# A change to a kernel

A Trainium2 kernel in raw Bass. Each change is traced through the code before it is run; then its result is given, and at the end why.

## The inputs

From the reference program:

~~~python
D_MODEL = 1024
BATCH = 1
SEQ = 256
DEPTH = 2
GRID_W = 64
CTX_LEN = 256
N_MIXERS = 4
HEAD_DIM = 64
ATTN_SCALE = HEAD_DIM ** -0.5
ROPE_THETA = 10000.0
NORM_EPS = 1e-6
Q_BLOCK = 128
N_MOD = 6
DA_HEADS = D_MODEL // (2 * HEAD_DIM)
NA_HEADS = D_MODEL // HEAD_DIM
NA_ROWS_MAX = 8
NA_COLS = 16
LRU_WIDTH = D_MODEL
LRU_BLOCK = 256
LRU_BLOCKS = LRU_WIDTH // LRU_BLOCK
LRU_CONV = 4
LRU_C = 8.0
GQA_Q_HEADS = D_MODEL // HEAD_DIM
GQA_KV_HEADS = GQA_Q_HEADS // 4
D_FF = 4 * D_MODEL
N_FOX = 6
N_DSA = 5
N_SB = 5
N_IDX_HEADS = 8
IDX_DIM = 64
TOPK_MAX = 256
N_MEM = 256
N_CA_HEADS = 4
CA_HEAD_DIM = 128
D_FF_2 = 2816
N_BRANCH = 3
HALF_STEP = 0.5
FGATE_BIAS_OFFSET = 3.0
FOX_W = N_FOX * HEAD_DIM
DSA_W = N_DSA * HEAD_DIM
SB_W = N_SB * HEAD_DIM
CA_W = N_CA_HEADS * CA_HEAD_DIM
IN_SPLITS = (3 * FOX_W, N_FOX, 3 * DSA_W, N_IDX_HEADS * IDX_DIM, IDX_DIM, N_IDX_HEADS, 3 * SB_W, N_BRANCH * D_MODEL)
_drawn_inputs = setup_inputs
def setup_inputs(seed=0):
    out = dict(first_inputs(seed))
    for name, value in second_inputs(seed + 1).items():
        if name != "x":
            out[name + "_2"] = value
    return out
def setup_inputs(seed=0):
    import zlib
    import numpy as np
    out = dict(_drawn_inputs(seed))
    spreads = {}
    factors = {'norm1_g': 6.374,
     'norm2_g': 3.005,
     'a_q_norm_g': 8.0,
     'a_k_norm_g': 8.0,
     'a_lambda_q1': 4.54,
     'a_lambda_k1': 5.833,
     'a_lambda_q2': 4.504,
     'a_lambda_k2': 5.464,
     'a_subln_g': 5.749,
     'b_q_norm_g': 8.0,
     'b_k_norm_g': 8.0,
     'b_rpb': 8.0,
     'ffn1_norm_2': 4.157,
     'mix_norm_2': 2.883,
     'b_fgate_2': 49.704,
     'ca_norm_2': 8.0,
     'mem_norm_2': 8.0,
     'ffn2_norm_2': 5.457,
     'final_norm_2': 7.895}
    for name, (base, spread) in spreads.items():
        noise = np.random.default_rng([zlib.crc32(name.encode()), seed]).standard_normal(out[name].shape)
        drawn = base * np.exp(spread * noise) if base else spread * noise
        out[name] = jnp.asarray(drawn.astype(out[name].dtype))
    for name, factor in factors.items():
        out[name] = (out[name] * factor).astype(out[name].dtype)
    return out
~~~

## The kernel

This version passes the check below. Parts that the changes do not touch are left out, as marked.

~~~python
import math
from contextlib import ExitStack
import numpy as np
import concourse.bass as bass
from concourse import mybir
F32 = mybir.dt.float32
F32R = mybir.dt.float32r
I32 = mybir.dt.int32
ALU = mybir.AluOpType
ACT = mybir.ActivationFunctionType
AXIS = mybir.AxisListType
P = 128
D = 1024
KT = D // P
S = 256
CTX = slice(0, S)
LAT = slice(S, 2 * S)
ALL = slice(0, 2 * S)
DEPTH = 2
# ... lines 20 to 51 left out
RING = 3
SPLIT = 2
# ... lines 54 to 69 left out
def constant_pack():
    parts = []
    def put(name, a):
        full = np.zeros((P, a.shape[1]), np.float32)
# ... lines 74 to 119 left out
class Pool:
    def __init__(self, banks, full, free):
        self.banks, self.full, self.free = banks, full, free
        self.n, self.emptied, self.where, self.otherwise = 0, 0, {}, set()
# ... lines 124 to 128 left out
    def take(self, key):
        assert key not in self.where, key
        t = self.where[key] = self.n
        self.n += 1
        at = self.following()
        self.order.append(at)
        self.left_out = 0
        self.last[at] = t
        return self.banks[at]
    def taken_by(self, key):
        return self.banks[self.order[self.where[key]]]
    def taken_at(self, key):
        return self.banks[self.order[self.where[key]]]
    def taken(self):
        return self.last.get(self.following(), -1) + 1
    def nth(self, key):
        return self.where[key] + 1
    def bank(self, key):
        t = self.where[key]
# ... lines 148 to 152 left out
    def emptied_otherwise(self, key):
        self.otherwise.add(self.where[key])
# ... lines 155 to 157 left out
    def more(self, sem, n=1):
        self.count[sem.name] = self.count.get(sem.name, 0) + n
        return self.count[sem.name]
# ... lines 161 to 195 left out
def modulation_step(i):
    places = (0, 1, 3, 5, 6)
    n = QK_MOD + i // 8 * 5 + (places.index(i % 8) if i % 8 in places else -99)
# ... lines 199 to 201 left out
MOD_FOLDED = {0: 1, 18: 2, 34: 3}
MOD_ADDED = {2: 1, 23: 2, 36: 3}
def modulation_group(n):
    return next((g, n - first) for g, (first, count) in enumerate(MOD_GROUPS) if first <= n < first + count)
# ... lines 206 to 212 stand in the diff
    with ctx:
        start = (nc.sbuf_base + 31) // 32 * 32
        here, where = [start], {}
        ctx.enter_context(nc.sbuf_tensor("arena", [P, ARENA // 4], F32))
        def over(name, shape, at, dt=F32):
            where[name] = at
            return nc.alloc_sbuf_tensor_at(name, shape, dt, offset=at)
        def place(name, shape, dt=F32):
            t = over(name, shape, here[0], dt)
            here[0] += (4 * int(np.prod(shape[1:])) + 31) // 32 * 32
            assert here[0] <= start + ARENA, name
            return t
        sems = {}
        def sem(name):
            sems[name] = ctx.enter_context(nc.semaphore(name))
            return sems[name]
# ... lines 229 to 234 stand in the diff
        HID1h = over("HID1h", [P, 2, CHUNK, 2 * S], where["BIG"], F32R)
        HID1l = over("HID1l", [P, 2, CHUNK, 2 * S], where["BIG"] + 4 * 2 * CHUNK * 2 * S, F32R)
        HID2 = over("HID2", [P, 2, FF2 // P, S], where["BIG"], F32R)
        HID2h, HID2l = HID2[:, 0, :, :], HID2[:, 1, :, :]
        ring = place("ring", [P, RING, SLOT])
        Wh = place("Wh", [P, SPLIT, SLOT], F32R)
        Wl = place("Wl", [P, SPLIT, SLOT], F32R)
        con = place("con", [P, CONST_W])
        cols = place("cols", [P, N_ROWS])
        MOD = place("MOD", [P, DEPTH, N_MOD * KT, 2])
        AM = place("AM", [P, 2, KT, 2])
        gq = place("gq", [P, 6])
        lamt = place("lamt", [P, 8])
        bfg = place("bfg", [P, DEPTH, N_FOX])
        RS = place("RS", [P, 2 * S])
        RM = place("RM", [P, S])
        XQ = place("XQ", [P, 2, 2 * S])
        T12 = place("T12", [P, 2, S])
        T1, T2 = T12[:, 0, :], T12[:, 1, :]
        NT = T12[:, :, :].rearrange("p a b -> p (a b)")
        Lb = place("Lb", [P, 4, 512])
        Pb = place("Pb", [P, 6, 512])
        PT = place("PT", [P, 2, 512])
        TMP = place("TMP", [P, 2, 512])
        SQ = place("SQ", [P, 2, 512])
        RQ = place("RQ", [P, 2, 512])
        mx = place("mx", [P, 2, 4])
        nm = place("nm", [P, 2, 2])
        rs = place("rs", [P, 3, 2])
        rr = place("rr", [P, 3, 2])
        scalars = where["Lb"] + 4 * 2 * 512
        lsum = over("lsum", [P, 3, 2, 4], scalars)
        osum = over("osum", [P, 3, 4], scalars + 96)
        omean = over("omean", [P, 2, 4], scalars + 160)
        oroot = over("oroot", [P, 2, 4], scalars + 192)
        otmp = over("otmp", [P, 4], scalars + 224)
        score = XQ
        nkeep = RQ[:, 1, :].rearrange("p (t k) -> p t k", k=S)
        work = RQ[:, 0, 0:S]
        top8 = place("top8", [P, 8])
        wix = place("wix", [P, 2, N_IDX])
        fg = place("fg", [P, 2, N_FOX])
        fgw = place("fgw", [P, 2, P])
        fga = place("fga", [P, 2, N_FOX])
        def squares(k):
            return Pb[:, k, :] if k < 6 else Lb[:, k - 6, :]
# ... lines 281 to 290 left out
        posi = over("posi", [P, S], where["BIG"] + 4 * 12032, I32)
# ... lines 292 to 297 left out
        bias = [BIG[:, 2048:4096], BIG[:, 12288:14336], HTf[:, 4:8, :], Oa[:, 4:8, :]]
# ... lines 299 to 318 left out
        def quarter(t, j):
            return t[:, j // 2, j % 2 * S:(j % 2 + 1) * S]
# ... lines 321 to 333 left out
        X_AT, MEM_AT = 8, 0
# ... lines 335 to 340 left out
        v_full, v_free = sem("v_full"), sem("v_free")
        A, V = Pool(pa, a_full, a_free), Pool(pv, v_full, v_free)
# ... lines 343 to 369 left out
        sum_ready = sem("sum_ready")
# ... lines 371 to 398 left out
        ch_rounded = sem("ch_rounded")
        cl_ready = sem("cl_ready")
        ix_used = sem("ix_used")
        ch_ready = sem("ch_ready")
# ... lines 403 to 408 stand in the diff
        m_ready = sem("m_ready")
        m_two = sem("m_two")
        z_log = sem("z_log")
        z_one = sem("z_one")
# ... lines 413 to 462 left out
        def ffn_weights(gu, down):
            w = gu.rearrange("(t p) (s n) -> p t s n", p=P, s=2)
# ... lines 465 to 470 left out
        def head_out(w, heads, last=slice(0, HEAD)):
            full = heads // 2
# ... lines 473 to 557 left out
        for name, key in (("norm1", "norm1_g"), ("norm2", "norm2_g"), ("bmod", "b_mod"), ("ffn1", "ffn1_norm_2"),
                          ("mix", "mix_norm_2"), ("ca", "ca_norm_2"), ("mem", "mem_norm_2"), ("ffn2", "ffn2_norm_2"),
                          ("subln", "a_subln_g")):
            put_rows(name, I[key].rearrange("l (k p) -> (l k) p", p=P))
        put_rows("final", I["final_norm_2"].rearrange("(k p) -> k p", p=P))
        for name, key in (("aq", "a_q_norm_g"), ("ak", "a_k_norm_g"), ("bq", "b_q_norm_g"), ("bk", "b_k_norm_g")):
# ... lines 564 to 572 left out
        def _(pe):
            seen = Seen()
            state = {"block": 0, "raw": 0, "split": 0, "used": 0}
            def mm(o, lhsT, rhs, start, stop, full=None):
                m = nc.tensor.matmul(o, lhsT=lhsT, rhs=rhs, start=start, stop=stop)
                if full is not None:
                    m.then_inc(full, 1)
            def turn(o, x, full=None):
                m = nc.tensor.transpose(o, x, C("ident"))
                if full is not None:
                    m.then_inc(full, 1)
# ... lines 584 to 603 left out
            def group3(pool, key, o, pairs, ready=False):
                if pool.taken():
                    pe.wait_ge(pool.free, pool.taken())
                bank = pool.take(key)
                for i, (a, b) in enumerate(pairs):
                    if ready:
                        pe.wait_ge(lo_ready, seen.more(lo_ready))
                    m = passes(o(bank), a, b, i == 0, i == len(pairs) - 1)
                m.then_inc(pool.full, 1)
            def group(pool, key, o, pairs):
                if pool.taken():
                    pe.wait_ge(pool.free, pool.taken())
# ... lines 616 to 623 left out
            def hx(k):
                return quarter(HTh, X_AT + k), quarter(HTl, X_AT + k)
            def quarters(at, rows=lambda k: slice(0, P)):
                return lambda k: (quarter(HTh, at(k))[rows(k), :], quarter(HTl, at(k))[rows(k), :])
            def linear(pool, key, n0, offsets, x, N, ready=False, rows=lambda k: slice(0, P), tile_ready=lo_ready,
# ... lines 629 to 631 left out
                def weight(k, c, m=P):
                    return wh[rows(k), k, c:c + m], wl[rows(k), k, c:c + m]
# ... lines 634 to 641 left out
            def side_by_side(keys, N, tiles, weight, x, tile_ready=lo_ready, between=lambda k: None):
                banks = []
                for pool, key in keys:
                    if pool.taken():
                        pe.wait_ge(pool.free, pool.taken())
                    banks.append(pool.take(key))
                for k in range(tiles):
# ... lines 649 to 651 left out
                    for j, (pool, key) in enumerate(keys):
                        m = passes(banks[j][:, 0:N], weight(k, j), x(k), k == 0, k == tiles - 1)
                        if k == tiles - 1:
                            m.then_inc(pool.full, 1)
# ... lines 656 to 659 left out
            def values_half(keys, toks, n, r, between={}):
                wh, wl = split_slot()
                for t, (pool, key) in enumerate(keys):
                    if t in between:
                        between[t]()
                    if r == 0:
                        if pool.taken():
                            pe.wait_ge(pool.free, pool.taken())
# ... lines 668 to 678 left out
                    if r:
                        m.then_inc(pool.full, 1)
# ... lines 681 to 690 left out
            def norm(key, tcols):
                N = tcols.stop - tcols.start
                if key in POOLED:
                    group(A, key, lambda b: b[:, 0:N],
                          [(C("ones")[:, 0:P], squares(0)[:, 0:N],
                            lambda: pe.wait_ge(sum_ready, seen.more(sum_ready, KT - 2))),
                           (C("ones")[:, 0:P], squares(KT - 1)[:, 0:N],
                            lambda: pe.wait_ge(sq_ready, seen.more(sq_ready, KT)))])
                else:
                    group(A, key, lambda b: b[:, 0:N],
                          [(C("ones")[:, 0:P], squares(k)[:, 0:N], lambda: pe.wait_ge(sq_ready, seen.more(sq_ready)))
# ... lines 702 to 713 left out
            def turn_rows(key, rows):
# ... lines 715 to 718 left out
                m.then_inc(v_full, 1)
# ... lines 720 to 876 left out
            def first_layer(i):
# ... lines 878 to 883 left out
                for j in range(order + 2):
                    if j < order:
# ... lines 886 to 890 left out
                        def weight(k, f):
                            return wh[:, k, f * P:(f + 1) * P], wl[:, k, f * P:(f + 1) * P]
# ... lines 893 to 920 left out
                if i == 0:
                    pe.wait_ge(q_ready, seen.more(q_ready, order))
                    todo = units("diff")
                    for pool, key in value_tiles(i, 1)[-2:]:
                        pe.wait_ge(pool.free, pool.nth(key))
# ... lines 926 to 934 left out
                    N, tc = 512, ALL
# ... lines 936 to 939 left out
                else:
                    pe.wait_ge(qn_ready, seen.more(qn_ready, order))
                    for pool, key in value_tiles(i, 1)[-2:]:
                        pe.wait_ge(pool.free, pool.nth(key))
                    near_attention(("att", i))
                    pe.wait_ge(v_free, V.nth((("att", i), "O", len(NEAR_STEPS) - 1)))
                    N, tc = S, LAT
                    src = quarters(lambda k: O_AT["near"] + k)
                for n in range(4):
                    if n == 0 and i == 0:
                        linear(V, ("o", i), 0, (0, P), src, N, True, tile_ready=None, between=head_done)
                    else:
                        linear(V, ("o", i), 2 * n, (0, P), src, N)
# ... lines 953 to 955 left out
                norm(("n2", i), tc)
                for c in range(FF1 // P // CHUNK + 1):
                    if i == DEPTH - 1 and c == MEMORY_CHUNK:
                        pe.wait_ge(mem_in, 16)
                        turn_in("m", memtok, 2)
                    if i == DEPTH - 1 and c == MEMORY_CHUNK + 1:
                        norm(("nm",), CTX)
                    if c < FF1 // P // CHUNK:
                        for j in range(0, CHUNK, 2):
                            linear(A, ("up", i), c * CHUNK + j, (0, P), ht(tc), N, c == 0 and j == 0)
                    if c:
                        pe.wait_ge(lo_ready, seen.more(lo_ready, CHUNK))
                        hid = (c - 1) % 2
                        for half in range(2):
                            linear(V, ("dn", i, c - 1), 4 * half, (0, P, 2 * P, 3 * P),
                                   lambda k: (HID1h[:, hid, k, 0:N], HID1l[:, hid, k, 0:N]), N)
            def ffn(l, which):
                tag = ("f", l, which)
                for j in range(FF2 // P):
                    wh, wl = split_slot()
                    keys = [(V, (tag, "g", j)), (V, (tag, "u", j))]
                    def weight(k, s):
                        return wh[:, k, s * P:(s + 1) * P], wl[:, k, s * P:(s + 1) * P]
                    if j == 0:
# ... lines 980 to 986 stand in the diff
                half = FF2 // P // 2
                for n in range(KT):
                    if V.taken():
                        pe.wait_ge(v_free, V.taken())
                    b = V.take(((tag, "dn"), n))
                    for r in range(2):
# ... lines 993 to 1005 left out
                        else:
                            m.then_inc(v_full, 1)
                            used(V, ((tag, "dn"), n))
            def section_pairs(tag, after):
                for j, (offsets, wide) in enumerate((((0, P), (P, P)), ((0, LAST_Q), (LAST_Q, P)), ((0, P), (P, P)))):
                    linear(A, (tag, "qk"), 2 * j, offsets, hx, S, wide=wide)
# ... lines 1012 to 1018 left out
            def mixer(l):
                pe.wait_ge(const_late, 16)
                norm(("mix", l), LAT)
# ... lines 1022 to 1025 left out
                def index(block_):
                    u = INDEXED[block_]
                    t, heads = INDEX_BANKS[u]
                    nk = P * (t + 1)
                    if A.taken():
                        pe.wait_ge(a_free, A.taken())
                    b = A.take(("ix", l, u))
                    for j, h in enumerate(heads):
                        mm(b[:, j * nk:(j + 1) * nk], IQ[sub(h), h // 2, t * P:(t + 1) * P], IK[sub(h), 0, 0:nk],
                           True, True, a_full if h == heads[-1] else None)
                def index_weights():
# ... lines 1037 to 1039 left out
                    b = V.take(("iw", l))
# ... lines 1041 to 1043 left out
                    m.then_inc(v_full, 1)
                for n in range(2):
                    linear(A, (("iq", l), "qk"), 2 * n, (0, P), hx, S, n == 0)
                turned(1)
                wh, wl = split_slot()
                group3(A, (("ik", l), 0), lambda b: b[:, 0:S], [((wh[:, k, 0:P], wl[:, k, 0:P]), hx(k)) for k in range(KT)])
# ... lines 1050 to 1197 left out
        def _(act):
            seen = Seen()
            steps = [0]
            def step(ins):
                steps[0] += 1
                ins.then_inc(act_step, 1)
                act.wait_ge(act_step, steps[0])
            qn_base = [0]
            prepared = [0]
            def prepare(parts=(0, 1)):
# ... lines 1208 to 1212 left out
                if parts[0] == 0:
                    act.wait_ge(w_ready[i % RING], loaded(i))
                    if p >= SPLIT:
                        full, value = done[splits[p - SPLIT]]
                        act.wait_ge(full, value)
# ... lines 1218 to 1221 left out
            def rounded(hi, t):
                act.wait_ge(t_ready, seen.more(t_ready))
                nc.scalar.activation(hi, t, ACT.Copy).then_inc(hi_ready, 1)
            def square(k, tcols, source):
                act.wait_ge(v_free, V.nth(source))
                nc.scalar.activation(squares(k)[:, 0:tcols.stop - tcols.start], XT[:, k, tcols], ACT.Square).then_inc(sq_ready, 1)
# ... lines 1228 to 1253 left out
            def norm(key, tcols, root, shift=None, mean=None, split=False, layer=0, rest=False):
                N = tcols.stop - tcols.start
# ... lines 1256 to 1259 left out
                else:
                    b, r = A.taken_at(key), root[:, 0:N]
                    nc.scalar.activation(r, b[:, 0:N], ACT.Ln, bias=C("eps"), scale=1.0 / D).then_inc(log_ready, 1)
# ... lines 1263 to 1279 left out
            def copy_group(g):
# ... lines 1281 to 1284 left out
                nc.scalar.activation(modtwo[:, g % 2, :], mod_sum[:, 0:256], ACT.Copy).then_inc(mod_copied, 1)
            def copy_folded(g):
# ... lines 1287 to 1291 left out
                nc.scalar.activation(modt[:, g % 2, 0:2 * n], b[:, 0:2 * n], ACT.Copy).then_inc(a_free, 1)
            def diff_attention(tag, todo, also):
                for i in range(HEAD_NORM_STEPS + 3):
# ... lines 1295 to 1324 left out
                    if h is not None:
                        act.wait_ge(a_full, A.nth((tag, "OT", h)))
                        b = A.bank((tag, "OT", h))
                        nc.scalar.activation(HTh[:, h, :], b[:, 0:512], ACT.Copy, scale=gq[:, 4:5]).then_inc(oh_ready, 1)
# ... lines 1329 to 1353 left out
            def first_layer(i):
# ... lines 1355 to 1369 left out
                for j in range(len(tiles) + 1):
                    if i and 1 <= j <= KT:
                        act.wait_ge(ct_ready, j)
                        nc.scalar.activation(HTh[:, j - 1, CTX], TMP[:, (j - 1) % 2, CTX], ACT.Copy).then_inc(ch_rounded, 1)
# ... lines 1374 to 1383 left out
                    if j >= 1:
# ... lines 1385 to 1390 left out
                        inverse_root(RQ[:, (j - 1) % 2, 0:n], XQ[:, (j - 1) % 2, 0:n], b[:, 0:n], HEAD)
# ... lines 1392 to 1402 left out
                if i == 0:
# ... lines 1404 to 1412 left out
                    N, tc = 512, ALL
                else:
                    near_attention(("att", i))
                    N, tc = S, LAT
                for n in range(4):
                    square_block(("o", i), n, 2, tc)
                norm(("n2", i), tc, RS, 3, layer=i, rest=True)
                for c in range(FF1 // P // CHUNK + 1):
                    if i == DEPTH - 1 and c == MEMORY_CHUNK + 1:
                        for k in range(KT):
                            square(k, CTX, ("m", k))
                        norm(("nm",), CTX, RM)
                    if c < FF1 // P // CHUNK:
                        if c >= 2:
                            act.wait_ge(v_full, V.nth((("dn", i, c - 2), KT - 1)))
                        for j in range(CHUNK):
                            copy((("up", i), c * CHUNK + j), XQ[:, j % 2, 0:N], lambda b: b[:, 0:N], 1.0, ACT.Relu)
                            if j % 2:
                                prepare()
                            rounded(HID1h[:, c % 2, j, 0:N], TMP[:, j % 2, 0:N])
                    if c == FF1 // P // CHUNK and i == DEPTH - 1:
# ... lines 1434 to 1440 left out
            def scaled(k):
                rounded(quarter(HTh, X_AT + k), TMP[:, k % 2, 0:S])
# ... lines 1443 to 1448 left out
                        prepare()
            def ffn(l, which):
                tag = ("f", l, which)
                for j in range(FF2 // P):
# ... lines 1453 to 1461 stand in the diff
                if l == 0 and which == 1:
                    act.wait_ge(ang_ok, seen.more(ang_ok))
                    nc.scalar.activation(C("sin"), C("sin"), ACT.Sin).then_inc(rope_ok, 1)
                    nc.scalar.activation(C("cos"), C("cos"), ACT.Sin).then_inc(rope_ok, 1)
                if which == 1 or l == DEPTH - 1:
# ... lines 1467 to 1480 left out
            def index(l, block_):
                u = INDEXED[block_]
                if u >= 2:
                    act.wait_ge(ix_used, l * 2 * N_IDX + sum(len(heads) for _, heads in INDEX_BANKS[:u - 1]))
                copy(("ix", l, u), TMP[:, u % 2, :], lambda b: b[:, 0:512], 1.0, ACT.Relu)
            def pairs_of(key, dst, scale=lambda j: 1.0, func=ACT.Copy, after=lambda j: None):
# ... lines 1487 to 1491 left out
            def section_values(key, dst):
                prepare()
                n = dst.shape[2]
                for t in range(2):
                    act.wait_ge(a_full, A.nth((key, t)))
                    b = A.bank((key, t))
                    if key[0] == "fv":
                        nc.scalar.activation(fga[:, t, :], b[:, n:n + N_FOX], ACT.Copy)
                    nc.scalar.activation(dst[:, t, :], b[:, 0:n], ACT.Copy).then_inc(a_free, 1)
# ... lines 1501 to 1504 left out
            def dsa_section(tag):
                for j, (x, t) in enumerate(pair_tiles(DQ, DK)):
                    if j == 2:
                        act.wait_ge(a_full, A.nth(((tag, "qk"), j)))
                        b = A.bank(((tag, "qk"), j))
                        nc.scalar.activation(x[0:HEAD, t, :], b[0:HEAD, 0:S], ACT.Copy, scale=SCALE)
                        nc.scalar.activation(x[HEAD:LAST_Q, t, :], b[HEAD:LAST_Q, 0:S], ACT.Copy).then_inc(a_free, 1)
# ... lines 1512 to 1515 left out
            def mixer(l):
                norm(("mix", l), LAT, RS, split=True, rest=True)
# ... lines 1518 to 1579 left out
                for n in range(KT):
# ... lines 1581 to 1583 left out
                    nc.scalar.activation(quarter(HTh, M_AT[n]), quarter(TMP, n % 4), ACT.Copy).then_inc(m_hi, 1)
# ... lines 1585 to 1616 left out
            act.wait_ge(v_full, V.nth("cond"))
# ... lines 1618 to 1634 left out
        def _(dve):
# ... lines 1636 to 1638 left out
            def step(ins):
                steps[0] += 1
                ins.then_inc(dve_step, 1)
                dve.wait_ge(dve_step, steps[0])
            def halves(tcols):
                return [x for x in ((CTX, 1), (LAT, 0)) if tcols in (x[0], ALL)]
            def copy_in(key, dst, src, lo=None):
                dve.wait_ge(v_full, V.nth(key))
# ... lines 1647 to 1665 left out
            def rest(hi, lo, t):
                dve.wait_ge(hi_ready, seen.more(hi_ready))
                v.tensor_tensor(lo, t, hi.bitcast(F32), ALU.subtract).then_inc(lo_ready, 1)
# ... lines 1669 to 1722 left out
            def root(key, r, N):
                dve.wait_ge(root_ready, seen.more(root_ready))
                if A.where[key]:
                    dve.wait_ge(a_free, A.where[key])
                x, r, t = A.taken_at(key)[:, 0:N], r[:, 0:N], NT[:, 0:N]
                step(v.scalar_tensor_tensor(t, r, -0.5 / D, r, ALU.mult, ALU.mult))
                v.scalar_tensor_tensor(t, x, D * EPS, t, ALU.add, ALU.mult).then_inc(a_free, 1)
                dve.wait_ge(a_free, A.nth(key))
                step(v.scalar_tensor_tensor(r, t, 1.5, r, ALU.add, ALU.mult))
            def normed(terms, shift):
                for k in range(KT + 1):
# ... lines 1734 to 1737 left out
                    if k:
                        j = k - 1
                        dve.wait_ge(hi_ready, seen.more(hi_ready))
                        for half, _, _ in terms:
                            t, hi = TMP[:, j % 2, half], HTh[:, j, half].bitcast(F32)
# ... lines 1743 to 1760 left out
            def residual_gated(keys, i, gate, tcols, per_block, tiles=range(KT), last=(0, 1)):
                for k in tiles:
                    dve.wait_ge(v_full, V.nth(keys(k)))
# ... lines 1764 to 1771 left out
            def residual(keys, factor, tiles=range(KT), per_block=0):
                for k in tiles:
                    dve.wait_ge(v_full, V.nth(keys(k)))
                    b = V.bank(keys(k))
                    v.scalar_tensor_tensor(XT[:, k, LAT], b[:, 0:S], factor, XT[:, k, LAT],
                                           ALU.mult, ALU.add).then_inc(v_free, 1)
# ... lines 1778 to 1782 left out
            def diff_attention(tag, todo, also):
                for i in range(HEAD_NORM_STEPS + 3):
                    if i < len(todo):
                        n = todo[i][2]
                        dve.wait_ge(v_full, V.nth((tag, "S", i, 1)))
# ... lines 1788 to 1790 left out
                    if 0 <= i - 1 < len(todo):
# ... lines 1792 to 1798 left out
                        v.scalar_tensor_tensor(p0, Pb[:, u % 3 * 2 + 1, 0:n], c, p0, ALU.mult, ALU.add).then_inc(pn_ready, 1)
# ... lines 1800 to 1805 left out
                    if 0 <= i - 3 < len(todo):
# ... lines 1807 to 1809 left out
                        v.tensor_copy(Oa[:, h, t * P:(t + 1) * P], O_BANK[:, 0:P]).then_inc(o_free, 1)
                    h = last_unit(i, 5)
                    if h is not None:
# ... lines 1813 to 1817 left out
                        v.scalar_tensor_tensor(omean[:, h % 2, :], osum[:, h % 3, :], 1.0 / P, otmp[:, :],
                                               ALU.mult, ALU.add).then_inc(om_ready, 1)
                    h = last_unit(i, 7)
                    if h is not None:
# ... lines 1822 to 1825 left out
                        v.scalar_tensor_tensor(r, otmp[:, :], 1.5, r, ALU.add, ALU.mult).then_inc(rn_ready, 1)
                    also(i)
            def attention(tag, todo, mask, scale, o_dst, also=lambda i: None):
                for i in range(len(todo) + 3):
                    if i < len(todo):
                        n = todo[i][2]
                        key = (tag, "S", i)
                        dve.wait_ge(v_full, V.nth(key))
                        b = V.bank(key)
                        v.tensor_tensor_reduce(Lb[:, i % 2 * 2, 0:n], b[:, 0:n], mask(*todo[i]), -scale, -NEG,
                                               ALU.add, ALU.min, nm[:, i % 2, 0:1]).then_inc(v_free, 1)
# ... lines 1837 to 1850 left out
            def near_attention(tag):
                for s in range(len(NEAR_STEPS) + 3):
                    if s < len(NEAR_STEPS):
# ... lines 1854 to 1856 left out
                        for m in range(2):
# ... lines 1858 to 1860 left out
                            dve.wait_ge(v_full, V.nth(key))
# ... lines 1862 to 1864 left out
                            v.tensor_tensor_reduce(Lb[:, at, LAT], b[:, LAT], bias[h // 4][:, t, h % 4, :], -1.0, first,
                                                   ALU.add, ALU.min, nm[:, s % 2, m:m + 1]).then_inc(v_free, 1)
# ... lines 1867 to 1882 left out
            def rotated(x, m, key, cos, sin, wide=()):
                step(v.tensor_tensor(T1[0:m, :], x, cos[0:m, :], ALU.mult))
                dve.wait_ge(v_full, V.nth(key))
# ... lines 1886 to 1894 left out
            def first_layer(i):
# ... lines 1896 to 1905 left out
                else:
                    dve.wait_ge(a_free, A.nth(("n1", i)))
# ... lines 1908 to 1911 left out
                for j in range(len(tiles) + 1):
                    if j < len(tiles):
                        x, c, which = tiles[j]
# ... lines 1915 to 1930 left out
                if i == 0:
# ... lines 1932 to 1941 left out
                    N, tc = 512, ALL
                else:
                    near_attention(("att", i))
                    N, tc = S, LAT
                residual_gated(lambda k: (("o", i), k), i, 2, tc, 2, last=(0,))
                norm_mod(("n2", i), tc, 1, i)
                prepare((1,))
                for c in range(FF1 // P // CHUNK + 1):
                    if i == DEPTH - 1 and c == MEMORY_CHUNK:
                        turn_in("m", 2)
                    if i == DEPTH - 1 and c == MEMORY_CHUNK + 1:
                        root(("nm",), RM, S)
                    if c < FF1 // P // CHUNK:
                        for j in range(CHUNK):
                            key = (("up", i), c * CHUNK + j)
                            t = TMP[:, j % 2, 0:N]
                            dve.wait_ge(a_free, A.nth(key))
                            v.tensor_tensor(t, XQ[:, j % 2, 0:N], XQ[:, j % 2, 0:N], ALU.mult).then_inc(t_ready, 1)
                            if j % 2:
                                prepare()
                            rest(HID1h[:, c % 2, j, 0:N], HID1l[:, c % 2, j, 0:N], t)
                    if c == FF1 // P // CHUNK and i == DEPTH - 1:
# ... lines 1964 to 1971 left out
            def scaled_rest(k):
                rest(quarter(HTh, X_AT + k), quarter(HTl, X_AT + k), TMP[:, k % 2, 0:S])
# ... lines 1974 to 1982 left out
            def ffn(l, which):
                tag = ("f", l, which)
                for j in range(FF2 // P):
                    if j == 0:
# ... lines 1987 to 1998 stand in the diff
                    if j:
                        prepare()
                    rest(HID2h[:, j, :], HID2l[:, j, :], t)
                    if l == 0 and which == 1 and j == 4:
                        angles()
                early = which == 2 and l < DEPTH - 1
                for k in range(KT):
# ... lines 2006 to 2008 left out
                    dve.wait_ge(v_full, V.nth(((tag, "dn"), k)))
                    b = V.bank(((tag, "dn"), k))
                    x = XT[:, k, LAT]
                    step(v.scalar_tensor_tensor(x, b[:, S:2 * S], 0.5, x, ALU.mult, ALU.add))
                    v.scalar_tensor_tensor(x, b[:, 0:S], 0.5, x, ALU.mult, ALU.add).then_inc(v_free, 1)
# ... lines 2014 to 2019 left out
            def search(t, part, parts):
# ... lines 2021 to 2023 left out
                if part == 0:
                    step(v.tensor_tensor(w, score[:, t, 0:n], causal, ALU.add))
# ... lines 2026 to 2031 left out
            def merge(l, br, blocks_=range(2)):
                dve.wait_ge(g_ready, 3 * l + br + 1)
                for n in [4 * c + j for c in blocks_ for j in range(4)]:
                    key = (("br", l, br), n)
                    dve.wait_ge(v_full, V.nth(key))
                    b = V.bank(key)
                    dst = (M[:, n, :], quarter(RQ, n % 4), T12[:, n % 2, :])[br]
# ... lines 2039 to 2041 left out
                    if br == 2:
# ... lines 2043 to 2046 left out
                        v.tensor_tensor(quarter(TMP, n % 4), M[:, n, :], dst, ALU.add).then_inc(t_ready, 1)
                    if n % 4 == 3:
                        prepare()
            def mixer(l):
# ... lines 2051 to 2053 left out
                def index(u):
                    t, heads = INDEX_BANKS[u]
                    nk = P * (t + 1)
                    dve.wait_ge(a_free, A.nth(("ix", l, u)))
                    s = score[:, t, 0:nk]
                    for j, h in enumerate(heads):
                        x = TMP[:, u % 2, j * nk:(j + 1) * nk]
                        if h == 0:
                            ins = v.tensor_scalar(s, x, wix[:, t, h:h + 1], None, ALU.mult)
                        else:
                            ins = v.scalar_tensor_tensor(s, x, wix[:, t, h:h + 1], s, ALU.mult, ALU.add)
                        ins.then_inc(ix_used, 1)
                        dve.wait_ge(ix_used, seen.more(ix_used))
                def index_weights():
                    dve.wait_ge(v_full, V.nth(("iw", l)))
# ... lines 2069 to 2113 left out
                def stick(step_):
# ... lines 2115 to 2124 left out
                    if h is not None:
                        dve.wait_ge(v_full, V.nth(("za", l, h)))
                        b = V.bank(("za", l, h))
                        v.tensor_tensor(ZL[:, h % 4, :], b[:, 0:512], ZL[:, h % 4, :], ALU.add).then_inc(v_free, 1)
                    h = stick_step(step_, 7)
                    if h is not None:
                        r, j = stick_place(h)
                        hi, lo = [quarter(x, j)[r, :] for x in (HTh, HTl)]
# ... lines 2133 to 2165 left out
            def angles():
# ... lines 2167 to 2173 left out
                step(v.tensor_scalar(T1, T1, magic, None, ALU.add))
                step(v.tensor_scalar(T1, T1, -magic, None, ALU.add))
# ... lines 2176 to 2178 left out
                for c in (turn1, turn2, turn3):
                    step(v.scalar_tensor_tensor(T2, T1, -c, T2, ALU.mult, ALU.add))
                lim = 3.1415925
                cos, sin = C("cos"), C("sin")
                step(v.tensor_scalar(cos, T2, pi / 2, None, ALU.add))
                step(v.tensor_scalar(T1, cos, pi, -2 * pi, ALU.is_gt, ALU.mult))
                step(v.tensor_tensor(cos, cos, T1, ALU.add))
# ... lines 2186 to 2188 left out
            for i in range(DEPTH):
                first_layer(i)
            for l in range(DEPTH):
# ... lines 2192 to 2195 left out
            root(("fin",), RS, S)
            for k in range(KT):
                v.scalar_tensor_tensor(HTf[:, k, LAT], XT[:, k, LAT], col("final", k), RS[:, 0:S],
                                       ALU.mult, ALU.mult).then_inc(h_ready, 1)
        @block.gpsimd
        def _(pool):
            def mask_columns(c, n):
                x = bias[c][:, n // 4, n % 4, :]
                nc.gpsimd.tensor_tensor(x, x, C("ncol"), ALU.add).then_inc(bias_ok, 1)
            steps = [0]
            def step(ins):
                steps[0] += 1
                ins.then_inc(pool_step, 1)
                pool.wait_ge(pool_step, steps[0])
            def context_norm():
                r, x, t = RS[:, CTX], PT[:, 1, CTX], PT[:, 0, CTX]
                g = nc.gpsimd
                pool.wait_ge(am_ready, 1)
                pool.wait_ge(a_free, A.nth(("n1", 1)))
                step(g.tensor_tensor(t, r, r, ALU.mult))
                step(g.tensor_tensor(t, t, x, ALU.mult))
                step(g.tensor_scalar(t, t, -0.5, 1.5, ALU.mult, ALU.add))
                step(g.tensor_tensor(r, r, t, ALU.mult))
                for k in range(KT + 1):
                    if k < KT:
# ... lines 2221 to 2224 left out
                        g.tensor_scalar(u, u, AM[:, 0, k, 1:2], MOD[:, 1, k, 1:2], ALU.mult, ALU.add).then_inc(ct_ready, 1)
                    if k:
                        j = k - 1
                        pool.wait_ge(ch_rounded, k)
# ... lines 2229 to 2240 stand in the diff
            nc.gpsimd.memset(fgw[:, :, :], 0.0)
            for tile, p0, n, lo, hi, src in row_loads:
                pool.dma_start(rowt[p0:p0 + n, tile, lo:hi], src).then_inc(rows_in, 16)
            for j, name in enumerate(("a_lambda_q1", "a_lambda_k1", "a_lambda_q2", "a_lambda_k2")):
                pool.dma_start(lamv[:, j, :], spread(I[name], [[1, HEAD]])).then_inc(small_in, 16)
            pool.dma_start(bfg[:, :, :], spread(I["b_fgate_2"], [[N_FOX, DEPTH], [1, N_FOX]])).then_inc(small_in, 16)
            for h in range(DA_HEADS):
                r = oroot[:, h % 2, :]
                pool.wait_ge(rn_ready, h + 1)
# ... lines 2250 to 2255 stand in the diff
            for c in range(2):
                for dst, src in bias_rows(c):
                    pool.dma_start(dst, src).then_inc(bias_in, 16)
                pool.wait_ge(bias_in, (c + 1) * 16 * 16)
# ... lines 2260 to 2267 left out
                    if part == 0:
                        pool.wait_ge(bias_late[c], 16 * 16)
                    for n in range(2 * part, 2 * part + 2):
                        mask_columns(2 + c, n)
# ... lines 2272 to 2279 stand in the diff
                        nc.gpsimd.memset(DQw[other_rows(h), h:4:2, :], 0.0)
                for h in range(2):
                    ins = nc.gpsimd.memset(FQ[other_rows(h), h:N_FOX:2, :], -1.0)
                ins.then_inc(pads_ready, 1)
# ... lines 2284 to 2288 left out
                        nc.gpsimd.tensor_tensor(z, z, C("before"), ALU.mult).then_inc(z_one, 1)
# ... lines 2290 to 2293 left out
                        nc.gpsimd.tensor_tensor(w, w, C("before"), ALU.mult).then_inc(z_att, 1)
                for n in range(KT):
                    pool.wait_ge(v_free, V.nth((("br", l, 1), n)))
                    nc.gpsimd.tensor_tensor(M[:, n, :], M[:, n, :], quarter(RQ, n % 4), ALU.add).then_inc(m_two, 1)
                for n in range(KT):
# ... lines 2299 to 2304 stand in the diff
        def _(sp):
            sp.dma_start(con[:, 0:P], I["pack"][:, 0:P]).then_inc(ident_in, 16)
            sp.dma_start(rowc[0:KT, 0, :], I["c"].rearrange("l (k p) -> (l k) p", p=P)).then_inc(cond_in, 16)
            sp.dma_start(rowc[KT:2 * KT, 0, :], I["c_ctx"].rearrange("(k p) -> k p", p=P)).then_inc(cond_in, 16)
            for i, (_, tiles, width, parts) in enumerate(blocks):
                if i >= RING:
                    if blocks[i - RING][0]:
                        sp.wait_ge(w_split, 2 * (splits.index(i - RING) + 1))
                    else:
                        full, value = done[i - RING]
                        sp.wait_ge(full, value)
# ... lines 2316 to 2349 left out
~~~

## The check

Each version is built for the chip and then run in the instruction-level simulator with its race detector on. The run must end, and the outputs must be finite and agree with the reference within bounds. A version can fail by a data race, a semaphore race, a deadlock, NaN or inf, wrong values, a read of memory that it has not written, or a refusal by the build. The simulator fills memory that was never written with NaN and refuses most reads of bytes that still belong to an earlier tile.

## Change 1, to the kernel above

~~~diff
--- before.py
+++ after.py
@@ -206,7 +206,7 @@
 HEAD_NORM_STEPS = 4 * DA_HEADS + 10
 NORMS = ([("n1", 0), ("n2", 0), ("n1", 1), ("n2", 1), ("nm",)]
          + [key for l in range(DEPTH) for key in ((("f", l, 1), "n"), ("mix", l), ("ca", l), (("f", l, 2), "n"))] + [("fin",)])
-POOLED = [(("f", l, which), "n") for l in range(DEPTH) for which in (1, 2)] + [("fin",)]
+POOLED = [key for key in NORMS if key not in (("n1", 0), ("nm",))]
 OUT_SPLITS = {30: 0, 31: 1, 33: 0, 35: 1}
 def program(nc, I, out):
     ctx = ExitStack()
@@ -229,6 +229,7 @@
         XT = place("XT", [P, KT, 2 * S])
         HTh = place("HTh", [P, KT, 2 * S], F32R)
         HTl = place("HTl", [P, KT, 2 * S], F32R)
+        HT = over("HT", [P, 2, KT, 2 * S], where["HTh"], F32R)
         HTf = over("HTf", [P, KT, 2 * S], where["HTh"])
         Oa = over("Oa", [P, KT, 2 * S], where["HTl"])
         BIG = place("BIG", [P, 14336])
@@ -403,6 +404,7 @@
         g_ready = sem("g_ready")
         z_dif = sem("z_dif")
         silu_ready = sem("silu_ready")
+        half_ready = sem("half_ready")
         log_ready = sem("log_ready")
         root_ready = sem("root_ready")
         m_hi = sem("m_hi")
@@ -980,7 +982,19 @@
                         side_by_side(keys, S, KT, weight, hx)
                     else:
                         for s, (pool, key) in enumerate(keys):
-                            group3(pool, key, lambda b: b[:, 0:S], [(weight(k, s), hx(k)) for k in range(KT)])
+                            if pool.taken():
+                                pe.wait_ge(pool.free, pool.taken())
+                            b = pool.take(key)
+                            for k in range(KT):
+                                hi, lo = weight(k, s)
+                                both = HT[:, :, (X_AT + k) // 2, (X_AT + k) % 2 * S:(X_AT + k) % 2 * S + S]
+                                if k:
+                                    nc.tensor.matmul(b[:, 0:S], lhsT=lo, rhs=hx(k)[0], start=False, stop=False)
+                                m = nc.tensor.matmul(b.rearrange("p (a n) -> p a n", a=2), lhsT=hi, rhs=both,
+                                                     start=k == 0, stop=k == KT - 1)
+                                if k == 0:
+                                    nc.tensor.matmul(b[:, 0:S], lhsT=lo, rhs=hx(k)[0], start=False, stop=False)
+                            m.then_inc(pool.full, 1)
                     used(V, (tag, "u", j))
                     if j == 0:
                         norm((tag, "n"), LAT)
@@ -1453,9 +1467,17 @@
                     if j == 0:
                         prepare()
                         norm((tag, "n"), LAT, RS)
+                    def half_copied(s):
+                        if j:
+                            key = (tag, "gu"[s], j)
+                            act.wait_ge(v_full, V.nth(key))
+                            nc.scalar.activation(quarter(PT, 2 * (j % 2) + s), V.taken_at(key)[:, S:2 * S],
+                                                 ACT.Copy).then_inc(half_ready, 1)
+                    half_copied(0)
                     act.wait_ge(v_free, V.nth((tag, "g", j)))
                     g = XQ[:, j % 2, 0:S]
                     nc.scalar.activation(g, g, ACT.Silu).then_inc(silu_ready, 1)
+                    half_copied(1)
                     if j:
                         prepare()
                     rounded(HID2h[:, j, :], TMP[:, j % 2, 0:S])
@@ -1987,12 +2009,21 @@
                         prepare()
                         root((tag, "n"), RS, S)
                     dve.wait_ge(v_full, V.nth((tag, "g", j)))
+                    if j:
+                        dve.wait_ge(half_ready, seen.more(half_ready))
                     b = V.bank((tag, "g", j))
-                    v.tensor_tensor(XQ[:, j % 2, 0:S], b[:, 0:S], RS[:, 0:S], ALU.mult).then_inc(v_free, 1)
+                    g = XQ[:, j % 2, 0:S]
+                    if j:
+                        step(v.tensor_tensor(g, b[:, 0:S], quarter(PT, 2 * (j % 2)), ALU.add))
+                    v.tensor_tensor(g, g if j else b[:, 0:S], RS[:, 0:S], ALU.mult).then_inc(v_free, 1)
                     dve.wait_ge(v_full, V.nth((tag, "u", j)))
+                    if j:
+                        dve.wait_ge(half_ready, seen.more(half_ready))
                     b = V.bank((tag, "u", j))
                     t = TMP[:, j % 2, 0:S]
-                    v.tensor_tensor(t, b[:, 0:S], RS[:, 0:S], ALU.mult).then_inc(v_free, 1)
+                    if j:
+                        step(v.tensor_tensor(t, b[:, 0:S], quarter(PT, 2 * (j % 2) + 1), ALU.add))
+                    v.tensor_tensor(t, t if j else b[:, 0:S], RS[:, 0:S], ALU.mult).then_inc(v_free, 1)
                     dve.wait_ge(v_free, V.nth((tag, "u", j)))
                     dve.wait_ge(silu_ready, seen.more(silu_ready))
                     v.tensor_tensor(t, t, XQ[:, j % 2, 0:S], ALU.mult).then_inc(t_ready, 1)
@@ -2229,12 +2260,12 @@
                         g.tensor_tensor(HTl[:, j, CTX], TMP[:, j % 2, CTX], HTh[:, j, CTX].bitcast(F32),
                                         ALU.subtract).then_inc(cl_ready, 1)
             added = [0]
-            def sum_squares(key):
-                at, a = NORMS.index(key) * KT, squares(0)[:, 0:S]
+            def sum_squares(key, N=S):
+                at, a = NORMS.index(key) * KT, squares(0)[:, 0:N]
                 pool.wait_ge(sq_ready, at + 1)
                 for k in range(1, KT - 1):
                     pool.wait_ge(sq_ready, at + k + 1)
-                    nc.gpsimd.tensor_tensor(a, a, squares(k)[:, 0:S], ALU.add).then_inc(sum_ready, 1)
+                    nc.gpsimd.tensor_tensor(a, a, squares(k)[:, 0:N], ALU.add).then_inc(sum_ready, 1)
                     added[0] += 1
                     pool.wait_ge(sum_ready, added[0])
             nc.gpsimd.memset(cT, 0.0).then_inc(c_zero, 1)
@@ -2250,6 +2281,8 @@
                 each = bass.AP(tensor=r.tensor, offset=r.offset, ap=[list(r.ap[0]), [1, 4], [0, P]])
                 o = Oa[:, h, :].rearrange("p (t d) -> p t d", d=P)
                 nc.gpsimd.tensor_tensor(o, o, each, ALU.mult).then_inc(on_ready, 1)
+            sum_squares(("n2", 0), 2 * S)
+            sum_squares(("n1", 1), 2 * S)
             pool.wait_ge(const_late, 16)
             pool.wait_ge(v_free, V.nth((("dn", 0, FF1 // P // CHUNK - 1), KT - 1)))
             context_norm()
@@ -2272,8 +2305,10 @@
             pool.wait_ge(v_free, V.nth((("att", 1), "O", len(NEAR_STEPS) - 1)))
             pool.dma_start(posi[:, :], spread(I["positions_2"], [[1, S]])).then_inc(pos_in, 16)
             pool.dma_start(memtok[:, :, :], I["mem_2"][0].rearrange("(t p) d -> p t d", p=P)).then_inc(mem_in, 16)
+            sum_squares(("n2", 1))
             for l in range(DEPTH):
                 sum_squares((("f", l, 1), "n"))
+                sum_squares(("mix", l))
                 pool.wait_ge(v_full, V.nth(((("f", l, 1), "dn"), KT - 1)))
                 if l == 0:
                     for h in range(2):
@@ -2299,6 +2334,7 @@
                     pool.wait_ge(m_hi, l * KT + n + 1)
                     nc.gpsimd.tensor_tensor(quarter(HTl, M_AT[n]), quarter(TMP, n % 4),
                                             quarter(HTh, M_AT[n]).bitcast(F32), ALU.subtract).then_inc(m_ready, 1)
+                sum_squares(("ca", l))
                 sum_squares((("f", l, 2), "n"))
             sum_squares(("fin",))
         @block.sync
~~~

### Trace

1. The diff, hunk by hunk:
- `POOLED` grows from five keys to every norm key except `("n1", 0)` and `("nm",)`.
- `HT` is a new name at `where["HTh"]`, `[P, 2, KT, 2 * S]`, F32R. No new bytes.
- `half_ready` is one new semaphore.
- The PE ffn, `j >= 1`, writes hi·hi into columns 0:256 and hi·lo into columns 256:512 of one V bank. lo·hi goes to columns 0:256.
- The ACT ffn copies columns 256:512 to `quarter(PT, 2 * (j % 2) + s)`.
- The DVE ffn adds that copy before the RS product.
- `sum_squares` gains a width `N`.
- Pool gains sums for `("n2", 0)` and `("n1", 1)` at 512, and for `("n2", 1)`, `("mix", l)` and `("ca", l)` at 256.

2. Does `HT` cover `HTh` and then `HTl`? `HTh` takes 4·8·512 = 16384 bytes, a multiple of 32, and `HTl` is the next `place`. `HT[:, 1]` starts 8·512 = 4096 elements later, which is 16384 bytes. For k = 0, X_AT + k = 8 gives tile 4, columns 0:256; `quarter(HTh, 8)` is `HTh[:, 4, 0:256]`. For k = 7, 15 gives tile 7, columns 256:512, again equal. The bytes are written as F32R through `scaled` and `scaled_rest`, under the names `HTh` and `HTl`. Nobody writes under the name `HT`, so everything rests on addresses. `HTf`, `Oa` and `HID2` are aliases built with the same `over`, but the printed lines do not show how the builder matches producers for a rounded operand. This stays a small residue.

3. Legality of the wide matmul. The moving operand is 128 partitions by 2·256 = 512 elements, with a step of 4096 elements in a later dimension, inside `HT`'s row of 8192. The output is 512 fp32 = 2048 bytes, one bank; the Trainium skill's PSUM page limits a matmul to exactly that. `b.rearrange("p (a n) -> p a n", a=2)` needs a 512-wide bank; attention reads `b[:, 0:512]` from V banks, so the width holds. Both tensors and slices are shown to take `rearrange`.

4. Accumulation flags. k = 0: the wide matmul has `start=True` and writes all 512 columns; then lo·hi adds to 0:256 with start false. k = 1: lo·hi adds, then the wide one adds. k = 7: lo·hi, then the wide one with `stop=True`, and `m` is that last matmul, so `m.then_inc(pool.full, 1)` follows the whole group. The PSUM page says matmuls complete in program order and that `first_mm` clears the bank's bits and then sets those of the elements it writes, so a narrow start-false matmul after it accumulates properly. The sum of the two halves is hi·hi + lo·hi + hi·lo, the same three products a split pair needs. One group uses the bank at a time.

5. Does j = 0 agree across engines? PE uses `side_by_side` on `[:, 0:S]` only. ACT's `half_copied` does nothing at `j` = 0, and DVE reads `b[:, 0:S]` directly. No stale half is read. By j = 1, PE has consumed the `lo_ready` waits for all eight tiles in `side_by_side`, so `HT` is fully written.

6. `half_ready` counts. At j = 1 ACT waits `v_full` for g, copies, count 1; DVE waits 1. ACT then waits `v_free` for g, runs Silu, waits `v_full` for u, copies, count 2; DVE waits 2. At j = 2 the values are 3 and 4, at j = 21 they are 41 and 42. Each call of `ffn` adds 42, followed by `seen.more`. Only ACT increments it, in order. No semaphore race.

7. Can these waits close a cycle? ACT's `half_copied(0)` needs PE's g; PE needs slot j, split by earlier `prepare` calls, and a bank freed by DVE. DVE's g product needs only g's half copy. `half_copied(1)` stands before `prepare()` at j; does u of j need that `prepare`? Both g and u read the one `wh, wl = split_slot()` taken before g, so a full g already shows slot j split. u's bank needs earlier releases, which DVE gives without any later ACT step. No cycle.

8. PSUM collision. DVE waits `half_ready` before reading the same bank, so the ACT and DVE reads are ordered. DVE increments `v_free` after its second instruction, and PE waits for it before retaking the bank; through DVE's wait the ACT read is ordered too. `V.taken_at(key)` is called after PE took the key, since the PE block comes first.

9. Same-engine hazards on DVE. `step(v.tensor_tensor(g, ...))` waits on `dve_step` before `g` is read again. The same holds for `t`. Each addition has one PSUM input and one SBUF input. `v_free` rises only on the in-place product, and ACT's Silu waits for it. `t` is read again after `v_free` of u.

10. Reuse of `PT`. At j = 1 quarters 2 and 3 are written, at j = 2 quarters 0 and 1, at j = 3 quarters 2 and 3 again. DVE's read of quarter 2 at j = 1 precedes `v_free` of g 1, which ACT waited for. Its read of quarter 3 precedes `t_ready` at j = 1, which `rounded` waited for. So j = 3 may write. `context_norm` uses `PT` in the first part, before layer 1's attention; ffn comes much later. The mixer's and cross attention's uses of `PT` are in left-out lines; the ffn input depends on their results.

11. Norm counts. PE's `norm` waits 6 more on `sum_ready`, then 8 more on `sq_ready`. `sum_squares` runs k = 1 to 6, six increments. Pool's order is n2 0, n1 1, n2 1, then f1, mix, ca, f2 per layer, then fin: the order of `NORMS` without the two excluded keys. For n2 0, `at` = 8 and Pool waits 9 up to 15; for n1 1, `at` = 16; n2 1, 24; nm takes 32 to 40 unpooled; f(0,1) starts at 40. The product with `ones` over `squares(0)` and `squares(7)` sums all eight tiles.

12. Widths. n2 0 has `tc = ALL`, N = 512, and Pool sums `2 * S`. n2 1, mix, ca are LAT or S wide. n1 1 supplies both `RS[:, CTX]` and LAT, and is summed at 512; its PE call is left out. `squares(6)` and `squares(7)` are `Lb[:, 0]` and `Lb[:, 1]`, clear of `scalars`, which starts at `Lb` slot 2.

13. Could Pool block in its new places? n2 0 comes after the eight head products; its squares depend on the output projection, which follows them. n1 1 comes after `dn 0`, and the next Pool work waited for `dn 0` anyway. n2 1 stands after the last near-attention wait; the memtok DMA, which PE awaits at `MEMORY_CHUNK`, is issued before it. mix precedes the pad memsets, but its squares follow the down projection, whose `v_full` the memsets already await. ca follows the last `m_ready`, on which the merged projection rests. No cycle.

14. Reuse of the squares. Pool reads them, then `sum_ready` reaches PE, then `a_full` reaches ACT's Ln or root, so a later ACT write into `Pb` or `Lb` is ordered behind Pool. Pool's chained additions wait on `sum_ready`, so `squares(0)` is never read before its previous addition lands.

15. Weighing. No fault is found. The riskiest new access is the wide matmul reading `HT[:, :, ...]` into a whole bank; the placement of `HTl` directly after `HTh` and the k = 0 `start` over 512 columns close it. What remains is the alias seen by the builder, and left-out users of `PT` and of the n1 1 norm. The forecast is a pass.

Verdict before the run: it passes the check (chance of passing: 80 in 100).

### Result

The version read memory that it had not written, or went out of bounds.

~~~text
RuntimeError: Attempt to read data for sbuf tensor HT_52 (id: 10) accessed memory that's potentially conflicting with
  - HTh_50 (line 219, 
~~~

## Trying a fix

The message, cut after "HTh_50 (line 219,", refuses a read through HT_52, id 10. Line 219 is the `alloc_sbuf_tensor_at` line in `over`, through which `place` also goes; it belongs to HTh_50. `scaled` writes the tiles under `HTh` and `scaled_rest` writes the remainders under `HTl`. From `j` = 1 the wide matmul reads both through `HT`, a separate allocation at the same address that nothing writes. The addresses agree, as step 2 computed, but the bytes still belong to the other tensors. The change's line `HT = over(...)` set this off. A repair must give reader and writers one tensor. Making `HTh` and `HTl` slices of a placed `HT`, as `HID2h` and `HID2l` are of `HID2`, keeps the wide matmul; `where` must keep both offsets for `HTf` and `Oa`.

~~~diff
--- before.py
+++ after.py
@@ -228,7 +228,7 @@
             return sems[name]
         XT = place("XT", [P, KT, 2 * S])
-        HTh = place("HTh", [P, KT, 2 * S], F32R)
-        HTl = place("HTl", [P, KT, 2 * S], F32R)
-        HT = over("HT", [P, 2, KT, 2 * S], where["HTh"], F32R)
+        HT = place("HT", [P, 2, KT, 2 * S], F32R)
+        HTh, HTl = HT[:, 0, :, :], HT[:, 1, :, :]
+        where["HTh"], where["HTl"] = where["HT"], where["HT"] + 4 * KT * 2 * S
         HTf = over("HTf", [P, KT, 2 * S], where["HTh"])
         Oa = over("Oa", [P, KT, 2 * S], where["HTl"])
~~~

Every rounded tile and remainder is now written and read as part of `HT`, so the wide matmul meets bytes of its own tensor. The total stays 2 · 16384 bytes and both offsets are unchanged. Indexing a slice again already works for `HID2h`. The new risks are a left-out line that needs `HTh` as a tensor rather than a slice, and a later fault in the new norm sums or the use of `PT`, hidden until now. A pass is likelier than not. Chance of passing: 77 in 100.

The patched version passed the check.

The run confirms that one tensor for writers and reader lifts the refusal, and it shows no fault behind it; the patched version was not run on a chip. The patch moves no bytes and changes no instruction order or wait: the program does the same as before, and only the check is quiet. It gives up neither an overlap nor any part of the change. No other printed place needs the same mending.

## Why change 1 failed

The deciding rule comes from the refusal and from the check's own sentence: most reads of bytes that still belong to an earlier tile are refused, so a read such as this matmul's must go through the tensor that wrote them. Before the change, tiles written through `HTh` and `HTl` were also read through them, by `hx`.

Only the checker objects: the Trainium skill's SBUF page describes an operand as one start address with steps and counts, so a chip would read the same intended bytes.

The trace in hindsight. Step 2 went wrong. It wrote "Nobody writes under the name `HT`, so everything rests on addresses", then left the alias as "a small residue" and asked only how the builder matches producers. Step 15 closed the access with "the placement of `HTl` directly after `HTh`". Both assumed that equal addresses satisfy the check. Step 5 made the same slip with "so `HT` is fully written": that holds for the bytes, but every write went through `HTh` or `HTl` and none through the tensor `HT`.

The check's text, "refuses most reads of bytes that still belong to an earlier tile", set against the writes through `quarter(HTh, ...)` and `quarter(HTl, ...)` and the operand `rhs=both`, pointed to the refusal before the run. The appeal to `HTf`, `Oa` and `HID2` did not help: `HID2h, HID2l = HID2[:, 0, :, :], HID2[:, 1, :, :]` are views of one tensor, the very form that the patched version adopts.

To carry over. When a change places a second tensor over bytes already in use, check that the bytes of each read through it were last written through that same tensor or a view of it; for most reads, a matmul's among them, matching addresses do not satisfy this simulator. To span two buffers in one operand, look for one allocation with both names as views of it.
